# A change to a kernel

A Trainium2 kernel in Tile. Each change is traced through the code before it is run; then its result is given, and at the end why.

## The inputs

From the reference program:

~~~python
D_MODEL = 1024
BATCH = 1
SEQ = 1024
DEPTH = 1
DEC_BATCH = 8
DEC_SEQ = 1
PAST_LEN = 256
PAGE_SIZE = 128
HEAD_DIM = 64
HPG = 4
GROUPS = ((128, 1), (512, 4), (2048, 16))
N_HEADS = len(GROUPS) * HPG
ATTN_W = N_HEADS * HEAD_DIM
ATTN_OUT_W = HPG * HEAD_DIM
D_CONV = D_MODEL
CONV_K = 31
D_FF = int(math.ceil(8 * D_MODEL / 3 / 256)) * 256
D_PLE = 256
N_BUCKETS = 32
MAX_DIST = 2048
BLK = 128
EPS = 1e-6
NEG = -1e30
SCALE = HEAD_DIM ** -0.5
IN_SPLITS = (ATTN_W, 2 * ATTN_W, 3 * ATTN_W, 3 * ATTN_W + 2 * D_CONV)
IN_W = 3 * ATTN_W + 2 * D_CONV + 2 * D_MODEL
kernel_name = 'hybrid_dilated_attn_conformer_conv_decoder_step'
_drawn_inputs = setup_inputs
def setup_inputs(seed: int = 0) -> dict:
    key = jax.random.key(seed)
    ks = jax.random.split(key, 32)
    f32 = jnp.float32
    def nrm(k, shape, scale):
        return scale * jax.random.normal(k, shape, f32)
    def gain(k, shape):
        return 1.0 + 0.05 * jax.random.normal(k, shape, f32)
    cl = [min(w, PAST_LEN) for (w, _) in GROUPS]
    return {
        'x_prompt': nrm(ks[0], (BATCH, SEQ, D_MODEL), 1.0),
        'x_sample': nrm(ks[1], (DEC_BATCH, DEC_SEQ, D_MODEL), 1.0),
        'p_prompt': nrm(ks[2], (DEPTH, BATCH, SEQ, D_PLE), 1.0),
        'p_sample': nrm(ks[3], (DEPTH, DEC_BATCH, DEC_SEQ, D_PLE), 1.0),
        'cache_kv_w128': nrm(ks[4], (DEPTH, DEC_BATCH, cl[0], 2, HPG, HEAD_DIM), 1.0),
        'cache_kv_w512': nrm(ks[5], (DEPTH, DEC_BATCH, cl[1], 2, HPG, HEAD_DIM), 1.0),
        'cache_kv_w2048': nrm(ks[6], (DEPTH, DEC_BATCH, cl[2], 2, HPG, HEAD_DIM), 1.0),
        'state_conv': nrm(ks[7], (DEPTH, DEC_BATCH, CONV_K - 1, D_CONV), 0.5),
        'rel_bias': nrm(ks[8], (N_BUCKETS, N_HEADS), 0.5),
        'norm_mix_pre': gain(ks[9], (DEPTH, D_MODEL)),
        'w_in': nrm(ks[10], (DEPTH, D_MODEL, IN_W), D_MODEL ** -0.5),
        'conv_w': nrm(ks[11], (DEPTH, CONV_K, D_CONV), CONV_K ** -0.5),
        'conv_b': nrm(ks[12], (DEPTH, D_CONV), 0.02),
        'conv_ln_g': gain(ks[13], (DEPTH, D_CONV)),
        'conv_ln_b': nrm(ks[14], (DEPTH, D_CONV), 0.02),
        'w_conv_out': nrm(ks[15], (DEPTH, D_CONV, D_MODEL), D_CONV ** -0.5),
        'w_attn_out': nrm(ks[16], (DEPTH, ATTN_OUT_W, D_MODEL), ATTN_OUT_W ** -0.5),
        'w_out': nrm(ks[17], (DEPTH, D_MODEL, D_MODEL), D_MODEL ** -0.5),
        'norm_mix_post': gain(ks[18], (DEPTH, D_MODEL)),
        'norm_ffn_pre': gain(ks[19], (DEPTH, D_MODEL)),
        'w_ffn_in': nrm(ks[20], (DEPTH, D_MODEL, 2 * D_FF), D_MODEL ** -0.5),
        'w_ffn_out': nrm(ks[21], (DEPTH, D_FF, D_MODEL), D_FF ** -0.5),
        'norm_ffn_post': gain(ks[22], (DEPTH, D_MODEL)),
        'ple_norm': gain(ks[23], (DEPTH, D_MODEL)),
        'w_ple_gate': nrm(ks[24], (DEPTH, D_MODEL, D_MODEL), D_MODEL ** -0.5),
        'w_ple_proj': nrm(ks[25], (DEPTH, D_PLE, D_MODEL), D_PLE ** -0.5),
    }
def setup_inputs(seed=0):
    import zlib
    import numpy as np
    out = dict(_drawn_inputs(seed))
    spreads = {}
    factors = {'conv_ln_b': 3.47, 'ple_norm': 23.245}
    for name, (base, spread) in spreads.items():
        noise = np.random.default_rng([zlib.crc32(name.encode()), seed]).standard_normal(out[name].shape)
        drawn = base * np.exp(spread * noise) if base else spread * noise
        out[name] = jnp.asarray(drawn.astype(out[name].dtype))
    for name, factor in factors.items():
        out[name] = (out[name] * factor).astype(out[name].dtype)
    return out
~~~

## The kernel

This version passes the check below. Parts that the changes do not touch are left out, as marked.

~~~python
from collections import deque
from contextlib import ExitStack
import numpy as np
import concourse.bass as bass
import concourse.tile as tile
from concourse import mybir
from concourse._compat import with_exitstack
from concourse.masks import make_identity
F32 = mybir.dt.float32
F32R = mybir.dt.float32r
AF = mybir.ActivationFunctionType
ALU = mybir.AluOpType
AX = mybir.AxisListType
P = 128
S = 1024
NS = 8
T = S + NS
D = 1024
KT = D // P
DFF = 2816
EPS = 1e-6
NEG = -1e30
GROUPS = ((128, 1), (512, 4), (2048, 16))
CH = ((0, 384), (384, 384), (768, 264))
CW = 384
SLOT = 1056
NSLOT = 42
NRAW = 3
LOW = 0
BUD = 2.6
CYCLES = [x for i in range(6) for x in (("t", i), ("u", i + 2))]
HID = (4, 4, 4, 4, 4, 2)
@with_exitstack
def decoder_step(ctx: ExitStack, tc: tile.TileContext, ins, outs):
    nc = tc.nc
    PSUM = bass.MemoryType.PSUM
    def pool(name, bufs, space=None):
        if space is None:
            return ctx.enter_context(tc.tile_pool(name=name, bufs=bufs))
        return ctx.enter_context(tc.tile_pool(name=name, bufs=bufs, space=space))
    const = pool("const", 1)
    actp = pool("actp", NSLOT)
    rawp = pool("rawp", NRAW)
# ... lines 44 to 47 left out
    psg = pool("psg", 3, PSUM)
    psa = pool("psa", 1, PSUM)
    uid = [0]
    def nm(s):
        uid[0] += 1
        return f"{s}_{uid[0]}"
    def act(s, dt=F32):
        return actp.tile([P, SLOT], dt, tag="act", name=nm(s))
    def sc(s, shape=(P, 512)):
        return scp.tile(list(shape), F32, tag="sc", name=nm(s))
    def rl(s):
        return rlp.tile([P, CW], F32, tag="rl", name=nm(s))
    def bank():
        return psg.tile([P, 512], F32, tag="g", name=nm("g"))
    ALLM = ["m", "S0", "S1", "PT", "O"]
    mtags = deque(ALLM)
    def misc():
        nonlocal mtags
        mtags.rotate(-1)
        return psa.tile([P, 512], F32, tag=mtags[-1], name=nm("m"))
    V, A, G, TE, SY = nc.vector, nc.scalar, nc.gpsimd, nc.tensor, nc.sync
    caches = [ins["cache_kv_w128"][0], ins["cache_kv_w512"][0], ins["cache_kv_w2048"][0]]
    state = ins["state_conv"]
    xT_in, pT_in = ins["xT"], ins["pT"]
    w_in, w_conv_out, w_out = ins["w_in"], ins["w_conv_out"], ins["w_out"]
    w_ffn_in, w_ple_gate = ins["w_ffn_in"], ins["w_ple_gate"]
    w_attn_out, w_ffn_out, w_ple_proj = ins["w_attn_out"], ins["w_ffn_out"], ins["w_ple_proj"]
    yT, kTo, vTo = outs["yT"], outs["kT"], outs["vT"]
    kvs = outs["kvs"]
    cvp, cvs = outs["cvp"], outs["cvs"]
    def scratch(name, shape):
        return dram.tile(list(shape), F32, name=name)
    d_gA = scratch("d_gA", (KT, P, T))
    d_gB = scratch("d_gB", (KT, P, T))
    d_mA = scratch("d_mA", (KT, P, T))
    d_x1 = scratch("d_x1", (KT, P, T))
    d_o = scratch("d_o", (3, 2, P, S))
    d_bias = [scratch(f"d_bias{g}", (P, 4, 384)) for g in range(3)]
    d_qkv = scratch("d_qkv", (P, 3, 768))
    ident = const.tile([P, P], F32, name="ident")
    make_identity(nc, ident)
    ones1 = const.tile([P, 1], F32, name="ones1")
    V.memset(ones1, 1.0)
    onesD = const.tile([P, P], F32, name="onesD")
    V.memset(onesD, 1.0 / D)
    mhalf = const.tile([P, 4], F32, name="mhalf")
    V.memset(mhalf, -0.5)
    ysp = const.tile([P, KT, NS], F32, name="ysp")
    taps = const.tile([P, KT, 31], F32, name="taps")
    vecs = const.tile([P, 8, KT], F32, name="vecs")
    NMs = [const.tile([P, 32], F32, name=f"nm{g}") for g in range(3)]
    Ls = [const.tile([P, 32], F32, name=f"l{g}") for g in range(3)]
    osm = const.tile([P, 2, NS], F32, name="osm")
    cc = const.tile([P, 44], F32, name="cc")
    (V_MIXPRE, V_CONVB, V_LNG, V_LNB, V_MIXPOST, V_FFNPRE, V_FFNPOST, V_PLE) = range(8)
    wq = []
    wt = {}
    w_emitted = [0, 0]
    def w_cols(w, c0, nk=KT):
        wq.append((w[c0 // P], nk))
        return len(wq) - 1
    def w_rows(w, k):
        wq.append((w[k * P:(k + 1) * P, :].rearrange("p (f m) -> p f m", m=P), 8))
        return len(wq) - 1
    raws = {}
    def ensure(i):
        i = min(i, len(wq) - 1)
        while w_emitted[1] <= i:
            while w_emitted[0] < min(w_emitted[1] + NRAW, len(wq)):
                j = w_emitted[0]
                src, n = wq[j]
                r = rawp.tile([P, 8 * P], F32, tag="raw", name=nm("raw"))
                SY.dma_start(r[:, :n * P].rearrange("p (k m) -> p k m", m=P), src)
                raws[j] = r
                w_emitted[0] += 1
            j = w_emitted[1]
            r, n = raws.pop(j), wq[j][1]
            hi, lo = act("wh", F32R), act("wl", F32R)
            A.activation(hi[:, :n * P], r[:, :n * P], AF.Copy)
            V.tensor_sub(lo[:, :n * P], r[:, :n * P], hi[:, :n * P].bitcast(F32))
            wt[j] = tuple(x[:, :n * P].rearrange("p (k m) -> p k m", m=P) for x in (hi, lo))
            w_emitted[1] += 1
    def W(i):
        return wt[i]
    bg = deque()
    def pump(us):
        tc.cur_priority += LOW
        while us > 0 and bg:
            try:
                us -= next(bg[0]) or 1.0
            except StopIteration:
                bg.popleft()
        tc.cur_priority -= LOW
    chains = []
    def tick():
        for ch in list(chains):
            ch[1] -= 1
            if ch[1] <= 0:
                try:
                    ch[1] = next(ch[0])
                except StopIteration:
                    chains.remove(ch)
    def drain_bg():
        pump(10 ** 9)
    def mm3(ps, n, hi_w, lo_w, xh, xl, first, last):
        TE.matmul(ps, hi_w, xh, start=first, stop=False)
        TE.matmul(ps, hi_w, xl, start=False, stop=False)
        TE.matmul(ps, lo_w, xh, start=False, stop=last)
    def gemm_bank(wi, xs, c, nk=KT):
        t0, n = CH[c]
        ps = bank()
        sp = W(wi)
        for k in range(nk):
            xh, xl = xs[k]
            mm3(ps[:, :n], n, sp[0][:, k], sp[1][:, k],
                xh[:, t0:t0 + n], xl[:, t0:t0 + n], k == 0, k == nk - 1)
        return ps
    def gemm_bank_rows(wis, f, xs, c):
        t0, n = CH[c]
        ps = bank()
        nk = len(wis)
        for k in range(nk):
            xh, xl = xs[k]
            sp = W(wis[k])
            mm3(ps[:, :n], n, sp[0][:, f], sp[1][:, f],
                xh[:, t0:t0 + n], xl[:, t0:t0 + n], k == 0, k == nk - 1)
        return ps
    def split_to(src, hi, lo, c):
        t0, n = CH[c]
        A.activation(hi[:, t0:t0 + n], src, AF.Copy)
        V.tensor_sub(lo[:, t0:t0 + n], src, hi[:, t0:t0 + n].bitcast(F32))
    def tok_blocks(c):
        n = CH[c][1]
        return [(b, b * P, min(P, n - b * P)) for b in range((n + P - 1) // P)]
    def token_rstd(acc, c):
        ps = misc()
        for b, o, n in tok_blocks(c):
            TE.transpose(ps[:n, o:o + P], acc[:, o:o + n], ident)
        cs = colp.tile([P, 3], F32, tag="col", name=nm("cs"))
        pv = ps[:, :CW].rearrange("p (b f) -> p b f", f=P)
        if c == 2:
            V.memset(cs, 1.0)
            V.tensor_reduce(cs[:, :2], pv[:, :2], axis=AX.X, op=ALU.add)
            V.tensor_reduce(cs[:NS, 2:3], pv[:NS, 2:3], axis=AX.X, op=ALU.add)
        else:
            V.tensor_reduce(cs, pv, axis=AX.X, op=ALU.add)
        r0 = colp.tile([P, 3], F32, tag="col", name=nm("r0"))
        V.tensor_scalar(r0, cs, 1.0 / D, EPS, op0=ALU.mult, op1=ALU.add)
        r1 = colp.tile([P, 3], F32, tag="col", name=nm("r1"))
        G.tensor_tensor(r1, r0, mhalf[:, :3], op=ALU.pow)
        return r1
    def bcast_cols(r1, c):
        rb = misc()
        for b, o, n in tok_blocks(c):
            TE.matmul(rb[:, o:o + n], r1[:n, b:b + 1].to_broadcast([n, P]), ident[:n, :n],
                      start=True, stop=True)
        return rb
    class SumSq:
        def __init__(self, c, slot=False):
            self.n, self.acc = CH[c][1], [None, None]
            self.pair = act("acc") if slot else None
        def add(self, f, src):
            n, e = self.n, f % 2
            if self.acc[e] is None:
                self.acc[e] = rl("acc") if self.pair is None else self.pair[:, e * CW:(e + 1) * CW]
                A.activation(self.acc[e][:, :n], src, AF.Square)
                return
            sq = sc("sq")
            A.activation(sq[:, :n], src, AF.Square)
            (G if e else V).tensor_add(self.acc[e][:, :n], self.acc[e][:, :n], sq[:, :n])
        def total(self):
            n = self.n
            V.tensor_add(self.acc[0][:, :n], self.acc[0][:, :n], self.acc[1][:, :n])
            return self.acc[0]
    def split_alt(src, hi, lo, c, f):
        t0, n = CH[c]
        A.activation(hi[:, t0:t0 + n], src, AF.Copy)
        (G if f % 2 else V).tensor_sub(lo[:, t0:t0 + n], src, hi[:, t0:t0 + n].bitcast(F32))
    def split_scaled(src, g, hi, lo, c):
        t0, n = CH[c]
        A.activation(hi[:, t0:t0 + n], src, AF.Identity, scale=g)
        V.scalar_tensor_tensor(lo[:, t0:t0 + n], src, g, hi[:, t0:t0 + n].bitcast(F32),
                               op0=ALU.mult, op1=ALU.subtract)
    def chunk_slots(name):
        sl = [act(name) for _ in range(4)]
        return sl, [sl[f // 2][:, f % 2 * CW:(f % 2 + 1) * CW] for f in range(KT)]
    def load_chunk(sl, src, c):
        t0, n = CH[c]
        for i, s in enumerate(sl):
            SY.dma_start(s[:, :2 * CW].rearrange("p (f t) -> p f t", t=CW)[:, :, :n],
                         src[2 * i:2 * i + 2, :, t0:t0 + n].rearrange("f p t -> p f t"))
    U0 = 2304
    wi_gate, wi_a, wi_qkv = {}, {}, {}
    triples = [(g, hp) for g in range(3) for hp in range(2)]
    for i in range(2):
        wi_gate[i] = w_cols(w_in, U0 + D + i * P)
        wi_a[i] = w_cols(w_in, U0 + i * P)
    for kind, i in CYCLES:
        if kind == "u":
            wi_gate[i] = w_cols(w_in, U0 + D + i * P)
            wi_a[i] = w_cols(w_in, U0 + i * P)
        else:
            g, hp = triples[i]
# ... lines 251 to 259 left out
    for G_ in HID:
        gu = []
        for j in range(0, G_, 2):
            gu.append([(w_cols(w_ffn_in, (h0 + j + e) * P), w_cols(w_ffn_in, DFF + (h0 + j + e) * P))
                       for e in range(2)])
        wi_ff.append((gu, [w_rows(w_ffn_out, h0 + j) for j in range(G_)]))
        h0 += G_
    wi_pp = [w_rows(w_ple_proj, k) for k in range(2)]
    wi_P = [w_cols(w_ple_gate, i * P) for i in range(KT)]
    xin = {}
    def vec(v, f):
        return vecs[:, v, f:f + 1]
    def load_x(c):
        xin[c] = chunk_slots("xin")
        load_chunk(xin[c][0], xT_in, c)
    load_x(0)
    SY.dma_start(vecs, ins["vecs"])
    ensure(1)
    load_x(1)
    ensure(3)
    load_x(2)
    SY.dma_start(cc, ins["cc"])
    SY.dma_start(taps, ins["taps"])
    hs = [(act("hh", F32R), act("hl", F32R)) for _ in range(KT)]
    def first_norm(c):
        n = CH[c][1]
        xs = xin[c][1]
        sq = SumSq(c)
        for f in range(KT):
            sq.add(f, xs[f][:, :n])
        yield 1
        r1 = token_rstd(sq.total(), c)
        yield 1
        rb = bcast_cols(r1, c)
        for f in range(KT):
            hf = sc("hf")
            V.scalar_tensor_tensor(hf[:, :n], xs[f][:, :n], vec(V_MIXPRE, f), rb[:, :n],
                                   op0=ALU.mult, op1=ALU.mult)
            split_alt(hf[:, :n], hs[f][0], hs[f][1], c, f)
            if f % 4 == 3:
                yield 1
    for _ in first_norm(0):
        pass
    def setup():
        strow = [act("strow") for _ in range(2)]
        for i in range(2):
            SY.dma_start(strow[i][:120, :D], state[i * 4:(i + 1) * 4].rearrange("b t c -> (b t) c"))
        for cp in range(4):
            ps = misc()
            for e in range(2):
                for i in range(2):
                    ct = cp * 2 + e
                    TE.transpose(ps[:, (e * 2 + i) * 120:(e * 2 + i + 1) * 120],
                                 strow[i][:120, ct * P:(ct + 1) * P], ident[:120, :120])
            pr = sc("stp")
            for e in range(2):
                ct = cp * 2 + e
# ... lines 317 to 319 left out
            V.tensor_reduce(ysp[:, cp * 2:cp * 2 + 2, :],
                            pr[:, :480].rearrange("p (c b t) -> p c b t", c=2, t=30),
                            axis=AX.X, op=ALU.add)
            for e in range(2):
                ct = cp * 2 + e
                V.tensor_scalar(ysp[:, ct], ysp[:, ct], vec(V_CONVB, ct), None, op0=ALU.add)
            yield
        tab = colp.tile([33, 12], F32, tag="tab", name="tab", bufs=1)
        V.memset(tab, 1.0)
        SY.dma_start(tab[:32], ins["rel_bias"])
        for g in range(3):
            oh = sc("oh", (32, 130))
            SY.dma_start(oh, ins["oh"][:, g])
            for h in range(4):
                ps = misc()
                TE.matmul(ps[:, :130], tab[:32, g * 4 + h:g * 4 + h + 1].to_broadcast([32, P]), oh,
                          start=True, stop=True)
                r = sc("brow", (P, 384))
                G.memset(r, NEG)
# ... lines 339 to 371 left out
    sbias = const.tile([P, 64], F32, name="sbias")
    ys = [None] * KT
    ysum = [None]
    def conv(ct, z, t38):
# ... lines 376 to 395 left out
        yield 1.3
    def pos_views(dst, src, g, t0, n):
        npr = min(n, S - t0)
        if g == 0:
# ... lines 400 to 412 left out
    def stat_col(g, blk, head):
        if g == 0:
            return blk * 4 + head
        if g == 1:
            return (blk % 2) * 16 + head * 4 + blk // 2
        return (blk // 4) * 16 + head * 4 + blk % 4
    def o_view(o, g, blk):
        if g == 0:
            return o[:, blk * P:(blk + 1) * P]
        if g == 1:
            r, half = blk // 2, blk % 2
            return o[:, :S].rearrange("p (l r) -> p r l", r=4)[:, r, half * P:(half + 1) * P]
        j, r = blk // 4, blk % 4
        return o[:, :S].rearrange("p (l j i r) -> p j r i l", j=2, i=2, r=4)[:, j, r]
    def attn_steps(g, hp, qT, kT, vtok, oT, release):
        for blk in range(8):
# ... lines 429 to 431 left out
            def qk(blk=blk, prev=prev, ko=ko, st=st):
                k0 = (blk - 1) * P if prev else blk * P
                nk = 256 - ko
                sp = [psa.tile([P, 512], F32, tag=f"S{h}", name=nm("S")) for h in range(2)]
# ... lines 436 to 452 left out
            def pt(prev=prev, st=st):
                ps = psa.tile([P, 512], F32, tag="PT", name=nm("PT"))
# ... lines 455 to 466 left out
            def pv(blk=blk, prev=prev, st=st):
                ps = psa.tile([P, 512], F32, tag="O", name=nm("O"))
# ... lines 469 to 483 left out
    def attn_slot():
        new = steps.popleft() if steps else None
        if len(flight) > 1 and flight[1] is not None:
            flight[1][2]()
        if len(flight) > 1:
            flight.pop()
        if new is not None:
            new[0]()
        if flight and flight[0] is not None:
            flight[0][1]()
        flight.appendleft(new)
    def attn_busy():
        return bool(steps) or any(f is not None for f in flight)
    def qkv_out(i, j, src, dstT):
        g, hp = triples[i]
        ps = misc()
# ... lines 500 to 510 left out
    def kv_prompt_out(g, hp, dst, srcT):
        d = dst[g][hp]
        if g == 0:
            SY.dma_start(d, srcT[:, S - P:S])
        elif g == 1:
            SY.dma_start(d.rearrange("p (r l) -> p r l", r=4),
                         srcT[:, :S].rearrange("p (r l) -> p r l", r=4)[:, :, P:])
        else:
            SY.dma_start(d, srcT[:, :S])
    def to_tok(srcT, name):
        tok = act(name)
        for b0 in range(0, 8, 4):
            ps = misc()
            for e in range(4):
                TE.transpose(ps[:, e * P:(e + 1) * P], srcT[:, (b0 + e) * P:(b0 + e + 1) * P], ident)
            A.activation(tok[:, b0 * P:(b0 + 4) * P], ps, AF.Copy)
        return tok
    held = {}
    def triple_bank(i, j, c):
        g, hp = triples[i]
        t0, n = CH[c]
        if c == 0:
            held[j] = act("qkv"[j] + "T")
        ps = gemm_bank(wi_qkv[i, j], hs, c)
        for dst, src in pos_views(held[j], ps, g, t0, n):
            A.activation(dst, src, AF.Copy, scale=0.125 if j == 0 else 1.0)
    def triple_done(i):
        g, hp = triples[i]
        qT, kT, vT = held[0], held[1], held[2]
        for j in range(3):
            qkv_out(i, j, None, held[j])
        vtok = to_tok(vT, "vtok")
        kv_prompt_out(g, hp, vTo, vT)
        kv_prompt_out(g, hp, kTo, kT)
        oT = act("oT")
        attn_steps(g, hp, qT, kT, vtok, oT, None)
    ohl = []
    def sample_attention():
        qkv = act("sq")
        SY.dma_start(qkv[:, :768], d_qkv[:, 0, :])
        score = colp.tile([P, 16, 4], F32, tag="score", name="score", bufs=1)
# ... lines 552 to 555 left out
        def load_kv(qi, t):
            kt = act("skv")
            kv = kt[:, :1024].rearrange("p (s f) -> p s f", s=4)
            if qi < 2:
                SY.dma_start(kv, c0[:, qi * 4:(qi + 1) * 4, t, :])
            elif qi == 2:
                SY.dma_start(kv, c1[:, :, 0, t, :])
            else:
                SY.dma_start(kv[:, 0], c2[:, 0, t, :])
                SY.dma_start(kt[:, 256:1024], d_qkv[:, 1 + t, :])
            return kt, kv
        def qv(g):
            return qkv[:, g * 256:(g + 1) * 256].rearrange("p (s f) -> p s f", s=1)
# ... lines 569 to 583 left out
        mx = colp.tile([P, 4], F32, tag="smx", name="smx", bufs=1)
        V.tensor_reduce(mx, score.rearrange("p s h -> p h s"), axis=AX.X, op=ALU.max)
        ps = misc()
        TE.transpose(ps[:4, :P], mx, ident)
        m4 = colp.tile([4, NS], F32, tag="m4", name="m4", bufs=1)
        V.tensor_reduce(m4, ps[:4, :P].rearrange("h (b k) -> h b k", k=16), axis=AX.X, op=ALU.max)
        m4x = colp.tile([4, NS, 16], F32, tag="m4x", name="m4x", bufs=1)
        V.tensor_copy(m4x, m4.rearrange("h (b o) -> h b o", o=1).to_broadcast([4, NS, 16]))
        ps = misc()
        TE.transpose(ps[:, :4], m4x.rearrange("h b k -> h (b k)"), ident[:4, :4])
        yield
        mb = colp.tile([P, 1, 4], F32, tag="mb", name="mb", bufs=1)
# ... lines 596 to 598 left out
        l4 = colp.tile([P, 4], F32, tag="l4", name="l4", bufs=1)
        V.tensor_reduce(l4, score.rearrange("p s h -> p h s"), axis=AX.X, op=ALU.add)
        yield
        acc = act("sacc")
# ... lines 603 to 615 left out
        ps = misc()
# ... lines 617 to 621 left out
        rd = colp.tile([P, 16], F32, tag="srd", name="srd", bufs=1)
# ... lines 623 to 625 left out
    def combine():
# ... lines 627 to 631 left out
        for which, src in ((0, NMs), (1, Ls)):
# ... lines 633 to 655 left out
            if which == 0:
                M = act("cM")
# ... lines 658 to 676 left out
        fh, fl = act("fh", F32R), act("fl", F32R)
        A.activation(fh[:16, :768], fv, AF.Copy)
        V.tensor_sub(fl[:16, :768], fv, fh[:16, :768].bitcast(F32))
        for hp in range(2):
            o3 = []
            for g in range(3):
                o = act("ogl")
                SY.dma_start(o[:, :S], d_o[g, hp])
                o3.append(o)
            ovs = [o[:, :S].rearrange("p (l r) -> p r l", r=4) for o in o3]
            for rp in range(2):
                for g in range(3):
                    ps = misc()
                    for e in range(2):
                        r1 = rp * 2 + e
                        for x in (fh, fl):
                            TE.matmul(ps[:, e * 256:(e + 1) * 256],
                                      sel[:16, (hp * 4 + r1) * P:(hp * 4 + r1 + 1) * P],
                                      x[:16, g * 256:(g + 1) * 256], start=x is fh, stop=x is fl)
                    v = ovs[g][:, rp * 2:rp * 2 + 2, :]
                    V.tensor_mul(v, v, ps.rearrange("p (r l) -> p r l", r=2))
# ... lines 698 to 700 left out
            V.tensor_copy(o3[0][:, S:T], osm[:, hp])
            hi, lo = act("oh", F32R), act("ol", F32R)
            A.activation(hi[:, :T], o3[0][:, :T], AF.Copy)
            V.tensor_sub(lo[:, :T], o3[0][:, :T], hi[:, :T].bitcast(F32))
            ohl.append((hi, lo))
            yield
    mtags = deque(["m"])
    def u_banks(i, c, sig):
        t0, n = CH[c]
        ps = gemm_bank(wi_gate[i], hs, c)
        s = rl("sg")
        A.activation(s[:, :n], ps[:, :n], AF.Sigmoid)
        sig[i, c] = s
    def a_banks(i, c, sig, zs):
        t0, n = CH[c]
        if c == 0:
            z = act("z")
            G.memset(z[:, :30], 0.0)
            zs[i] = z, colp.tile([P, 38], F32, tag="t38", name=nm("t38"), bufs=4)
        z, t38 = zs[i]
        ps = gemm_bank(wi_a[i], hs, c)
        s = sig.pop((i, c))
        npr = min(n, S - t0)
        V.tensor_mul(z[:, 30 + t0:30 + t0 + npr], ps[:, :npr], s[:, :npr])
        if c < 2:
            return
        V.tensor_mul(t38, ps[:, 226:264], s[:, 226:264])
        ps = misc()
        TE.transpose(ps[:38, :P], t38, ident)
        r = sc("zrow", (38, P))
        A.activation(r, ps[:38, :P], AF.Copy)
        SY.dma_start(cvp[:, i * P:(i + 1) * P], r[:30, :])
        SY.dma_start(cvs[:, 29, i * P:(i + 1) * P], r[30:38, :])
        bg.append(conv(i, z, t38))
    def u_pair(i):
        sig, zs = {}, {}
        for c in range(3):
            ensure(wi_gate[i] + 1)
            u_banks(i, c, sig)
            pump(BUD)
        for c in range(3):
            ensure(wi_a[i] + 1)
            a_banks(i, c, sig, zs)
            attn_slot()
            pump(BUD)
    def first_pairs():
        sig, zs = {}, {}
        for c in range(3):
            if c < 2:
                chains.append([first_norm(c + 1), 0])
            for i in range(2):
                if c == 0 and i == 0:
                    ensure(wi_a[1])
                u_banks(i, c, sig)
                tick()
                if c == 2:
                    ensure(wi_a[1] + 1 + 2 * i)
                a_banks(i, c, sig, zs)
                tick()
                if c == 2:
                    ensure(wi_a[1] + 2 + 2 * i)
        while chains:
            tick()
        xin.clear()
    def triple(i):
        for j in range(3):
            for c in range(3):
                ensure(wi_qkv[i, j] + 1)
                triple_bank(i, j, c)
                attn_slot()
                pump(BUD)
        while attn_busy():
            attn_slot()
        triple_done(i)
        if i == 5:
            bg.append(sample_attention())
    first_pairs()
    bg.appendleft(setup())
    for kind, i in CYCLES:
        (u_pair if kind == "u" else triple)(i)
    while attn_busy():
        attn_slot()
    def layer_norm():
        for c in range(3):
            t0, n = CH[c]
            mb = misc()
            TE.matmul(mb[:, :n], onesD, ysum[0][:, t0:t0 + n], start=True, stop=True)
            sq = SumSq(c)
            for f in range(KT):
                yv = ys[f][:, t0:t0 + n]
                V.tensor_sub(yv, yv, mb[:, :n])
                sq.add(f, yv)
                if f % 2:
                    yield
            r1 = token_rstd(sq.total(), c)
            yield
            rb = bcast_cols(r1, c)
# ... lines 798 to 818 left out
    def swish():
        for c in range(3):
            t0, n = CH[c]
            for f in range(KT):
                split_alt(ys[f][:, t0:t0 + n], ss[f][0], ss[f][1], c, f)
                yield
    bg.append(swish())
    ensure(wi_A[1])
    for c in range(3):
        t0, n = CH[c]
        for f in range(KT):
            ga = rl("ga")
            SY.dma_start(ga[:, :n], d_gA[f, :, t0:t0 + n])
            ps = gemm_bank_rows(wi_A, f, ohl, c)
            o = sc("mA")
            V.tensor_mul(o[:, :n], ps[:, :n], ga[:, :n])
            SY.dma_start(d_mA[f, :, t0:t0 + n], o[:, :n])
            pump(1)
    drain_bg()
    def blocks(wis, fn, per):
        for b0 in range(0, len(wis), per):
            blk = wis[b0:b0 + per]
            for c in range(3):
                for e, wi in enumerate(blk):
                    if c == 0:
                        ensure(wi + (1 if e + 1 < per else 0))
                    fn(b0 + e, wi, c)
                    if c == 2:
                        ensure(blk[-1] + 1 + min(e, 3))
    mixs = [(act("mh", F32R), act("ml", F32R)) for _ in range(KT)]
    def c_bank(f, wi, c):
        t0, n = CH[c]
        gb, ma = rl("gb"), rl("ma")
        SY.dma_start(gb[:, :n], d_gB[f, :, t0:t0 + n])
        SY.dma_start(ma[:, :n], d_mA[f, :, t0:t0 + n])
        ps = gemm_bank(wi, ss, c)
        V.tensor_mul(gb[:, :n], ps[:, :n], gb[:, :n])
        V.tensor_add(gb[:, :n], gb[:, :n], ma[:, :n])
        split_to(gb[:, :n], mixs[f][0], mixs[f][1], c)
    blocks(wi_C, c_bank, 4)
    def norm_chain(c, ms, sq, v_post, d_res, v_pre, dsts, d_save):
        t0, n = CH[c]
        yield 1
        r1 = token_rstd(sq.total(), c)
        yield 1
        rb = bcast_cols(r1, c)
        sq2 = SumSq(c)
        for f in range(KT):
            mv = ms[f][:, t0:t0 + n]
            if f % 2 == 0:
                res = act("res")
                SY.dma_start(res[:, :2 * CW].rearrange("p (f t) -> p f t", t=CW)[:, :, :n],
                             d_res[f:f + 2, :, t0:t0 + n].rearrange("f p t -> p f t"))
            V.scalar_tensor_tensor(mv, mv, vec(v_post, f), rb[:, :n], op0=ALU.mult, op1=ALU.mult)
            V.tensor_add(mv, mv, res[:, f % 2 * CW:f % 2 * CW + n])
            sq2.add(f, mv)
            if d_save is not None:
                SY.dma_start(d_save[f, :, t0:t0 + n], mv)
            else:
                split_scaled(mv, vec(v_pre, f), dsts[f][0], dsts[f][1], c)
            if f % 4 == 3:
                yield 1
        r1 = token_rstd(sq2.total(), c)
        yield 1
        rb = bcast_cols(r1, c)
        if d_save is None:
            A.activation(rbs[:, t0:t0 + n], rb[:, :n], AF.Copy)
            return
        for f in range(KT):
            hf = sc("hf")
            V.scalar_tensor_tensor(hf[:, :n], ms[f][:, t0:t0 + n], vec(v_pre, f), rb[:, :n],
                                   op0=ALU.mult, op1=ALU.mult)
            split_alt(hf[:, :n], dsts[f][0], dsts[f][1], c, f)
            if f % 4 == 3:
                yield 1
    ms = [act("mo") for _ in range(KT)]
    accs = [None] * 3
    def o_bank(f, wi, c):
        t0, n = CH[c]
        if f == 0:
            accs[c] = SumSq(c)
        ps = gemm_bank(wi, mixs, c)
        A.activation(ms[f][:, t0:t0 + n], ps[:, :n], AF.Copy)
        accs[c].add(f, ms[f][:, t0:t0 + n])
        tick()
        if f == KT - 1:
            chains.append([norm_chain(c, ms, accs[c], V_MIXPOST, xT_in, V_FFNPRE, mixs, d_x1), 0])
    blocks(wi_O, o_bank, 8)
    h2 = mixs
    def cache_copies():
        for g in range(3):
            Lg = caches[g].shape[1]
            for b in range(NS):
                tc.keep_in_program_order(
                    SY.dma_start(kvs[g][b, :Lg - 1].rearrange("s t h d -> s (t h d)"),
                                 caches[g][b, 1:].rearrange("s t h d -> s (t h d)")))
                yield 4
        for b in range(NS):
            tc.keep_in_program_order(SY.dma_start(cvs[b, :29, :], state[b, 1:, :]))
            yield 4
    chains.append([cache_copies(), 40])
    hid = [(act("uh", F32R), act("ul", F32R)) for _ in range(4)]
    fac = [act("fa") for _ in range(KT)]
    def gu_pair(pi, e, wg, wu, c):
        t0, n = CH[c]
        ps = gemm_bank(wg, h2, c)
        tick()
        s = sc("sl")
        A.activation(s[:, :n], ps[:, :n], AF.Silu)
        ps = gemm_bank(wu, h2, c)
        tick()
        V.tensor_mul(s[:, :n], ps[:, :n], s[:, :n])
        hh, hl = hid[pi * 2 + e]
        split_to(s[:, :n], hh, hl, c)
    def ffn_out(gi, wo, f, c):
        t0, n = CH[c]
        ps = gemm_bank_rows(wo, f, hid[:len(wo)], c)
        fv = fac[f][:, t0:t0 + n]
        if gi == 0:
            V.tensor_copy(fv, ps[:, :n])
        else:
            V.tensor_add(fv, fv, ps[:, :n])
        if f % 2:
            tick()
    for gi, (gu, wo) in enumerate(wi_ff[:-1]):
        for pi, pairs in enumerate(gu):
            nxt = gu[pi + 1][0][0] if pi + 1 < len(gu) else wo[0]
            for c in range(3):
                for e, (wg, wu) in enumerate(pairs):
                    if c == 0:
                        ensure(wu + (1 if e == 0 else 0))
                    gu_pair(pi, e, wg, wu, c)
                    if c == 2:
                        ensure(nxt + 2 * e + 1)
        ensure(wo[-1])
        for c in range(3):
            for f in range(KT):
                ffn_out(gi, wo, f, c)
        ensure(wo[-1] + 3)
    gu, wo = wi_ff[-1]
    gi = len(wi_ff) - 1
    def last_hidden(c):
        for e, (wg, wu) in enumerate(gu[0]):
            ensure(wu + 1)
            gu_pair(0, e, wg, wu, c)
    def last_out(c):
        ensure(wo[-1])
        accs[c] = SumSq(c)
        for f in range(KT):
            ffn_out(gi, wo, f, c)
            t0, n = CH[c]
            accs[c].add(f, fac[f][:, t0:t0 + n])
        chains.append([norm_chain(c, fac, accs[c], V_FFNPOST, d_x1, V_PLE, h2, None), 0])
    rbs = act("rbs")
    last_hidden(0)
    for c in range(3):
        if c < 2:
            last_hidden(c + 1)
        last_out(c)
    pTs = []
    def load_p():
        for k in range(2):
            pin = act("pin")
            SY.dma_start(pin[:, :T], pT_in[k])
            h, l = act("pTh", F32R), act("pTl", F32R)
            A.activation(h[:, :T], pin[:, :T], AF.Copy)
            V.tensor_sub(l[:, :T], pin[:, :T], h[:, :T].bitcast(F32))
            pTs.append((h, l))
    load_p()
    def p_bank(f, wi, c):
        t0, n = CH[c]
        ps = gemm_bank(wi, h2, c)
        tick()
        g = sc("pg")
        V.tensor_mul(g[:, :n], ps[:, :n], rbs[:, t0:t0 + n])
        A.activation(g[:, :n], g[:, :n], AF.Sigmoid)
        ps = gemm_bank_rows(wi_pp, f, pTs, c)
        V.tensor_mul(g[:, :n], g[:, :n], ps[:, :n])
        yv = fac[f][:, t0:t0 + n]
        V.tensor_add(yv, yv, g[:, :n])
        SY.dma_start(yT[f, :, t0:t0 + n], yv)
    blocks(wi_P, p_bank, 4)
def _t5_bucket(dist):
    n_b, max_d = 32, 2048
    dist = np.asarray(dist).astype(np.int32)
    ex = n_b // 2
    d = np.maximum(dist, 1).astype(np.float32)
    large = ex + np.floor(np.log(d / ex) / np.log(max_d / ex) * (n_b - ex)).astype(np.int32)
    large = np.minimum(large, n_b - 1)
    return np.where(dist < ex, dist, large).astype(np.int32)
def _constants():
    oh = np.zeros((32, 3, 130), np.float32)
    for g, (win, dil) in enumerate(GROUPS):
        for i in range(129):
            oh[int(_t5_bucket((128 - i) * dil)), g, i] = 1.0
    ohs = np.zeros((33, 16, P), np.float32)
    for kc in range(16):
        for s in range(16):
            if s < 8:
                j, dil = 128 - (kc * 8 + s), 1
            elif s < 12:
                j, dil = 64 - (kc * 4 + s - 8), 4
            elif s == 12:
                j, dil = 16 - kc, 16
            else:
                j, dil = 0, 1
            for b in range(NS):
                ohs[int(_t5_bucket(j * dil)), s, b * 16 + kc] = 1.0
                if s > 12 and kc:
                    ohs[32, s, b * 16 + kc] = NEG
    cc = np.zeros((P, 44), np.float32)
# ... lines 1030 to 1039 left out
_INS = ['x_prompt', 'x_sample', 'p_prompt', 'p_sample', 'cache_kv_w128', 'cache_kv_w512', 'cache_kv_w2048',
# ... lines 1041 to 1043 left out
_TILED = ('w_in', 'w_conv_out', 'w_out', 'w_ffn_in', 'w_ple_gate')
_VECS = ('norm_mix_pre', 'conv_b', 'conv_ln_g', 'conv_ln_b', 'norm_mix_post', 'norm_ffn_pre',
         'norm_ffn_post', 'ple_norm')
_OUTS = {'yT': (KT, P, T), 'kT0': (2, P, 128), 'kT1': (2, P, 512), 'kT2': (2, P, 1024),
# ... lines 1048 to 1066 left out
def _rows(k, v, g):
    n = k.shape[2]
    r = np.stack([k.reshape(256, n).T, v.reshape(256, n).T], 1)
    if g == 1:
        r = r.reshape(4, n // 4, 2, 256).swapaxes(0, 1)
    elif g == 2:
        r = r.reshape(2, 4, 2, n // 16, 2, 256).transpose(3, 0, 2, 1, 4, 5)
    return np.ascontiguousarray(r).reshape(1, 1, n, 2, 4, 64)
def kernel(**inputs):
# ... lines 1076 to 1080 left out
    arrays, ins, outs = {}, {}, {}
    for name, a in laid.items():
        arrays[f"in_{name}_dram"] = a
        ins[name] = nc.dram_tensor(f"in_{name}_dram", a.shape, mybir.dt.from_np(a.dtype), kind="ExternalInput").ap()
    for name, shape in _OUTS.items():
        outs[name] = nc.dram_tensor(f"out_{name}_dram", shape, F32, kind="ExternalOutput").ap()
# ... lines 1087 to 1097 left out
~~~

## The check

Each version is built for the chip and then run in the instruction-level simulator with its race detector on. The run must end, and the outputs must be finite and agree with the reference within bounds. A version can fail by a data race, a semaphore race, a deadlock, NaN or inf, wrong values, a read of memory that it has not written, or a refusal by the build. The simulator fills memory that was never written with NaN and refuses most reads of bytes that still belong to an earlier tile. Tile gives a tile its slot at its first write; tiles of one tag take their slots in the order in which the code first writes them, while other ready work may be reordered; a deadlock over slots is found when the kernel is built. The race detector takes semaphore waits and drains, with what follows from them, as order. Queue order serves between TensorE's matmuls and transposes, except in the row-tile case below; on another engine it does not order a compute instruction's write after an earlier compute instruction's read, whatever the distance. It also counts as data races, when nothing orders them, two engines on one PSUM bank and 32-partition quadrant, reads included; two matmuls from different row tiles of one tiling mode into one bank and quadrant; and two Pool instructions in which different Q7 cores both read or both write the same 16 partitions, the cores being counted from each operand's start partition. A wait on an engine's compute instruction covers its earlier compute instructions. Most reads of SBUF or PSUM bytes last written under another tensor's name are refused, padding included.

## Change 1, to the kernel above

~~~diff
--- before.py
+++ after.py
@@ -28,6 +28,8 @@
 NRAW = 3
 LOW = 0
 BUD = 2.6
+RATE = 0.7
+POOLX = True
 CYCLES = [x for i in range(6) for x in (("t", i), ("u", i + 2))]
 HID = (4, 4, 4, 4, 4, 2)
 @with_exitstack
@@ -81,6 +83,7 @@
     d_gB = scratch("d_gB", (KT, P, T))
     d_mA = scratch("d_mA", (KT, P, T))
     d_x1 = scratch("d_x1", (KT, P, T))
+    d_pp = scratch("d_pp", (KT, P, T))
     d_o = scratch("d_o", (3, 2, P, S))
     d_bias = [scratch(f"d_bias{g}", (P, 4, 384)) for g in range(3)]
     d_qkv = scratch("d_qkv", (P, 3, 768))
@@ -138,15 +141,17 @@
             except StopIteration:
                 bg.popleft()
         tc.cur_priority -= LOW
-    chains = []
-    def tick():
-        for ch in list(chains):
-            ch[1] -= 1
-            if ch[1] <= 0:
+    chains = deque()
+    def tick(us):
+        if chains:
+            ch = chains[0]
+            ch[1] += us * RATE
+            while ch[1] > 0:
                 try:
-                    ch[1] = next(ch[0])
+                    ch[1] -= next(ch[0])
                 except StopIteration:
-                    chains.remove(ch)
+                    chains.popleft()
+                    break
     def drain_bg():
         pump(10 ** 9)
     def mm3(ps, n, hi_w, lo_w, xh, xl, first, last):
@@ -214,7 +219,7 @@
                 return
             sq = sc("sq")
             A.activation(sq[:, :n], src, AF.Square)
-            (G if e else V).tensor_add(self.acc[e][:, :n], self.acc[e][:, :n], sq[:, :n])
+            (G if e and POOLX else V).tensor_add(self.acc[e][:, :n], self.acc[e][:, :n], sq[:, :n])
         def total(self):
             n = self.n
             V.tensor_add(self.acc[0][:, :n], self.acc[0][:, :n], self.acc[1][:, :n])
@@ -222,7 +227,7 @@
     def split_alt(src, hi, lo, c, f):
         t0, n = CH[c]
         A.activation(hi[:, t0:t0 + n], src, AF.Copy)
-        (G if f % 2 else V).tensor_sub(lo[:, t0:t0 + n], src, hi[:, t0:t0 + n].bitcast(F32))
+        (G if f % 2 and POOLX else V).tensor_sub(lo[:, t0:t0 + n], src, hi[:, t0:t0 + n].bitcast(F32))
     def split_scaled(src, g, hi, lo, c):
         t0, n = CH[c]
         A.activation(hi[:, t0:t0 + n], src, AF.Identity, scale=g)
@@ -272,8 +277,9 @@
     def load_x(c):
         xin[c] = chunk_slots("xin")
         load_chunk(xin[c][0], xT_in, c)
+    SY.dma_start(vecs, ins["vecs"])
     load_x(0)
-    SY.dma_start(vecs, ins["vecs"])
+    ensure(0)
     ensure(1)
     load_x(1)
     ensure(3)
@@ -287,19 +293,36 @@
         sq = SumSq(c)
         for f in range(KT):
             sq.add(f, xs[f][:, :n])
-        yield 1
+            yield 0.3
         r1 = token_rstd(sq.total(), c)
-        yield 1
+        yield 1.5
         rb = bcast_cols(r1, c)
         for f in range(KT):
             hf = sc("hf")
             V.scalar_tensor_tensor(hf[:, :n], xs[f][:, :n], vec(V_MIXPRE, f), rb[:, :n],
                                    op0=ALU.mult, op1=ALU.mult)
             split_alt(hf[:, :n], hs[f][0], hs[f][1], c, f)
-            if f % 4 == 3:
-                yield 1
-    for _ in first_norm(0):
-        pass
+            yield 0.8
+    rb0 = rl("rb0")
+    def start_norm():
+        xs = xin[0][1]
+        for f in range(KT):
+            split_scaled(xs[f], vec(V_MIXPRE, f), hs[f][0], hs[f][1], 0)
+        sq = SumSq(0)
+        for f in range(KT):
+            sq.add(f, xs[f])
+        yield 1
+        r1 = token_rstd(sq.total(), 0)
+        yield 1
+        rb = bcast_cols(r1, 0)
+        A.activation(rb0, rb[:, :CW], AF.Copy)
+    def start_again():
+        xs = xin[0][1]
+        for f in range(KT):
+            hf = sc("hf")
+            V.scalar_tensor_tensor(hf[:, :CW], xs[f], vec(V_MIXPRE, f), rb0, op0=ALU.mult, op1=ALU.mult)
+            split_alt(hf[:, :CW], hs[f][0], hs[f][1], 0, f)
+            yield 0.8
     def setup():
         strow = [act("strow") for _ in range(2)]
         for i in range(2):
@@ -705,13 +728,17 @@
             ohl.append((hi, lo))
             yield
     mtags = deque(["m"])
-    def u_banks(i, c, sig):
+    def u_banks(i, c, sig, rb=None):
         t0, n = CH[c]
         ps = gemm_bank(wi_gate[i], hs, c)
         s = rl("sg")
-        A.activation(s[:, :n], ps[:, :n], AF.Sigmoid)
+        if rb is not None:
+            V.tensor_mul(s[:, :n], ps[:, :n], rb)
+            A.activation(s[:, :n], s[:, :n], AF.Sigmoid)
+        else:
+            A.activation(s[:, :n], ps[:, :n], AF.Sigmoid)
         sig[i, c] = s
-    def a_banks(i, c, sig, zs):
+    def a_banks(i, c, sig, zs, rb=None):
         t0, n = CH[c]
         if c == 0:
             z = act("z")
@@ -721,6 +748,8 @@
         ps = gemm_bank(wi_a[i], hs, c)
         s = sig.pop((i, c))
         npr = min(n, S - t0)
+        if rb is not None:
+            V.tensor_mul(s, s, rb)
         V.tensor_mul(z[:, 30 + t0:30 + t0 + npr], ps[:, :npr], s[:, :npr])
         if c < 2:
             return
@@ -745,22 +774,39 @@
             pump(BUD)
     def first_pairs():
         sig, zs = {}, {}
-        for c in range(3):
-            if c < 2:
-                chains.append([first_norm(c + 1), 0])
+        ch = start_norm()
+        next(ch)
+        order = [(i, k) for i in range(2) for k in range(2)]
+        held = {}
+        for n_, (i, k) in enumerate(order):
+            ensure(n_)
+            if n_ < 2:
+                next(ch, None)
+            if k == 0:
+                u_banks(i, 0, sig, rb0)
+            else:
+                a_banks(i, 0, sig, zs, rb0)
+            if n_ == 1:
+                for _ in ch:
+                    pass
+                chains.append([first_norm(1), 0])
+            if n_ > 1:
+                tick(5)
+        ensure(wi_a[1])
+        chains.append([start_again(), 0])
+        chains.append([first_norm(2), 0])
+        for c in range(1, 3):
             for i in range(2):
-                if c == 0 and i == 0:
-                    ensure(wi_a[1])
                 u_banks(i, c, sig)
-                tick()
+                tick(5)
                 if c == 2:
                     ensure(wi_a[1] + 1 + 2 * i)
                 a_banks(i, c, sig, zs)
-                tick()
+                tick(5)
                 if c == 2:
                     ensure(wi_a[1] + 2 + 2 * i)
         while chains:
-            tick()
+            tick(5)
         xin.clear()
     def triple(i):
         for j in range(3):
@@ -858,9 +904,8 @@
     blocks(wi_C, c_bank, 4)
     def norm_chain(c, ms, sq, v_post, d_res, v_pre, dsts, d_save):
         t0, n = CH[c]
-        yield 1
         r1 = token_rstd(sq.total(), c)
-        yield 1
+        yield 4
         rb = bcast_cols(r1, c)
         sq2 = SumSq(c)
         for f in range(KT):
@@ -874,12 +919,12 @@
             sq2.add(f, mv)
             if d_save is not None:
                 SY.dma_start(d_save[f, :, t0:t0 + n], mv)
+                yield 1.3
             else:
                 split_scaled(mv, vec(v_pre, f), dsts[f][0], dsts[f][1], c)
-            if f % 4 == 3:
-                yield 1
+                yield 1.8
         r1 = token_rstd(sq2.total(), c)
-        yield 1
+        yield 3
         rb = bcast_cols(r1, c)
         if d_save is None:
             A.activation(rbs[:, t0:t0 + n], rb[:, :n], AF.Copy)
@@ -889,8 +934,7 @@
             V.scalar_tensor_tensor(hf[:, :n], ms[f][:, t0:t0 + n], vec(v_pre, f), rb[:, :n],
                                    op0=ALU.mult, op1=ALU.mult)
             split_alt(hf[:, :n], dsts[f][0], dsts[f][1], c, f)
-            if f % 4 == 3:
-                yield 1
+            yield 0.8
     ms = [act("mo") for _ in range(KT)]
     accs = [None] * 3
     def o_bank(f, wi, c):
@@ -900,7 +944,7 @@
         ps = gemm_bank(wi, mixs, c)
         A.activation(ms[f][:, t0:t0 + n], ps[:, :n], AF.Copy)
         accs[c].add(f, ms[f][:, t0:t0 + n])
-        tick()
+        tick(n / 100)
         if f == KT - 1:
             chains.append([norm_chain(c, ms, accs[c], V_MIXPOST, xT_in, V_FFNPRE, mixs, d_x1), 0])
     blocks(wi_O, o_bank, 8)
@@ -912,24 +956,24 @@
                 tc.keep_in_program_order(
                     SY.dma_start(kvs[g][b, :Lg - 1].rearrange("s t h d -> s (t h d)"),
                                  caches[g][b, 1:].rearrange("s t h d -> s (t h d)")))
-                yield 4
+                yield
         for b in range(NS):
             tc.keep_in_program_order(SY.dma_start(cvs[b, :29, :], state[b, 1:, :]))
-            yield 4
-    chains.append([cache_copies(), 40])
+            yield
+    copies = cache_copies()
     hid = [(act("uh", F32R), act("ul", F32R)) for _ in range(4)]
     fac = [act("fa") for _ in range(KT)]
     def gu_pair(pi, e, wg, wu, c):
         t0, n = CH[c]
         ps = gemm_bank(wg, h2, c)
-        tick()
+        tick(n / 100)
         s = sc("sl")
         A.activation(s[:, :n], ps[:, :n], AF.Silu)
         ps = gemm_bank(wu, h2, c)
-        tick()
         V.tensor_mul(s[:, :n], ps[:, :n], s[:, :n])
         hh, hl = hid[pi * 2 + e]
         split_to(s[:, :n], hh, hl, c)
+        tick(n / 100 - 1)
     def ffn_out(gi, wo, f, c):
         t0, n = CH[c]
         ps = gemm_bank_rows(wo, f, hid[:len(wo)], c)
@@ -938,8 +982,6 @@
             V.tensor_copy(fv, ps[:, :n])
         else:
             V.tensor_add(fv, fv, ps[:, :n])
-        if f % 2:
-            tick()
     for gi, (gu, wo) in enumerate(wi_ff[:-1]):
         for pi, pairs in enumerate(gu):
             nxt = gu[pi + 1][0][0] if pi + 1 < len(gu) else wo[0]
@@ -950,6 +992,8 @@
                     gu_pair(pi, e, wg, wu, c)
                     if c == 2:
                         ensure(nxt + 2 * e + 1)
+                    elif gi:
+                        next(copies, None)
         ensure(wo[-1])
         for c in range(3):
             for f in range(KT):
@@ -957,6 +1001,7 @@
         ensure(wo[-1] + 3)
     gu, wo = wi_ff[-1]
     gi = len(wi_ff) - 1
+    rbs = act("rbs")
     def last_hidden(c):
         for e, (wg, wu) in enumerate(gu[0]):
             ensure(wu + 1)
@@ -969,31 +1014,40 @@
             t0, n = CH[c]
             accs[c].add(f, fac[f][:, t0:t0 + n])
         chains.append([norm_chain(c, fac, accs[c], V_FFNPOST, d_x1, V_PLE, h2, None), 0])
-    rbs = act("rbs")
     last_hidden(0)
     for c in range(3):
         if c < 2:
             last_hidden(c + 1)
         last_out(c)
-    pTs = []
-    def load_p():
-        for k in range(2):
-            pin = act("pin")
-            SY.dma_start(pin[:, :T], pT_in[k])
-            h, l = act("pTh", F32R), act("pTl", F32R)
-            A.activation(h[:, :T], pin[:, :T], AF.Copy)
-            V.tensor_sub(l[:, :T], pin[:, :T], h[:, :T].bitcast(F32))
-            pTs.append((h, l))
-    load_p()
+    def pp_chunk(c):
+        t0, n = CH[c]
+        pin, h, l = act("pin"), act("pTh", F32R), act("pTl", F32R)
+        pv, hv, lv = (x[:, :2 * CW].rearrange("p (k t) -> p k t", t=CW)[:, :, :n] for x in (pin, h, l))
+        SY.dma_start(pv, pT_in[:, :, t0:t0 + n].rearrange("k p t -> p k t"))
+        A.activation(hv, pv, AF.Copy)
+        V.tensor_sub(lv, pv, hv.bitcast(F32))
+        ensure(wi_pp[1])
+        for f in range(KT):
+            ps = bank()
+            for k in range(2):
+                sp = W(wi_pp[k])
+                mm3(ps[:, :n], n, sp[0][:, f], sp[1][:, f], hv[:, k], lv[:, k], k == 0, k == 1)
+            o = rl("pp")
+            A.activation(o[:, :n], ps[:, :n], AF.Copy)
+            SY.dma_start(d_pp[f, :, t0:t0 + n], o[:, :n])
+            tick(n / 400)
+    for c in range(3):
+        pp_chunk(c)
     def p_bank(f, wi, c):
         t0, n = CH[c]
+        pp = rl("ppr")
+        SY.dma_start(pp[:, :n], d_pp[f, :, t0:t0 + n])
         ps = gemm_bank(wi, h2, c)
-        tick()
+        tick(n / 100 - 1)
         g = sc("pg")
         V.tensor_mul(g[:, :n], ps[:, :n], rbs[:, t0:t0 + n])
         A.activation(g[:, :n], g[:, :n], AF.Sigmoid)
-        ps = gemm_bank_rows(wi_pp, f, pTs, c)
-        V.tensor_mul(g[:, :n], g[:, :n], ps[:, :n])
+        V.tensor_mul(g[:, :n], g[:, :n], pp[:, :n])
         yv = fac[f][:, t0:t0 + n]
         V.tensor_add(yv, yv, g[:, :n])
         SY.dma_start(yT[f, :, t0:t0 + n], yv)
~~~

### Trace

1. The hunks in order:
 - Constants `RATE = 0.7` and `POOLX = True` are added.
 - A DRAM scratch `d_pp` of (8, 128, 1032) is added.
 - `chains` becomes a deque, and `tick(us)` advances only `chains[0]`, by credit.
 - `SumSq.add` and `split_alt` gain `and POOLX`.
 - The `vecs` load moves before `load_x(0)`, and `ensure(0)` is added.
 - `first_norm` gets finer yields. `rb0` (tag `rl`), `start_norm` and `start_again` are new.
 - `u_banks` and `a_banks` take an optional `rb`.
 - `first_pairs` is rewritten around `order` and three chains.
 - `norm_chain` gets new yield costs.
 - `o_bank`, `gu_pair` and `ffn_out` tick differently, and the cache copies leave the chains.
 - `rbs = act("rbs")` moves up. `load_p` becomes `pp_chunk`, which goes through `d_pp` (tags `act`, `g`, `rl`).
 - `p_bank` reads `d_pp` instead of doing the second GEMM.

2. `POOLX` is True, so `G if e and POOLX else V` picks the same engine as before. `vecs` is a constant tile with one DMA writer, and moving that load earlier only puts it further ahead of its readers. `ensure(0)` followed by `ensure(1)` splits the same weights as `ensure(1)` alone. These three hunks close here.

3. Semantics of `tick`: each call does `ch[1] += us * RATE`, then runs a generator segment while the credit is positive, subtracting the yielded value after the segment. A segment is therefore emitted once the total credit exceeds the sum of all earlier yields. On StopIteration the chain is popped and its leftover credit is lost; the next chain waits for the next tick. Nothing in `tick` or `gemm_bank` makes a consumer wait until the chain has emitted its writes. Tile takes dependencies from the order in which the code issues accesses, so a read issued before its write is not held for that write.

4. `start_norm` against its first consumer. The segments are:
 - (a) the eight `split_scaled` calls and `sq.add`, then `yield 1`;
 - (b) `token_rstd`, then `yield 1`;
 - (c) `bcast_cols` and `A.activation(rb0, rb[:, :CW], AF.Copy)`.

 In `first_pairs`, `next(ch)` before the loop runs (a). At `n_ = 0`, `if n_ < 2: next(ch, None)` runs (b) and stops at the second yield. Then `k == 0` gives `u_banks(0, 0, sig, rb0)`, which issues `V.tensor_mul(s[:, :n], ps[:, :n], rb)`. At `n_ = 1`, `next(ch, None)` runs (c).

5. Does anything write `rb0` before `n_ = 0` reads it? `rb0 = rl("rb0")` only creates the tile. The one printed writer is the activation in (c), issued a whole iteration later. The tile has no first write, hence no contents of its own, when the multiply by it is issued. The left-out lines cannot help: `rb0` is named only in `start_norm`, `start_again` and `first_pairs`, which are all printed. This suspicion leads to a read of unwritten memory. The later `for _ in ch: pass` at `n_ = 1` comes too late for it.

6. The rest of that path: at `n_ = 1`, `a_banks(0, 0, sig, zs, rb0)` follows (c), so `rb0` has been issued by then. In `a_banks`, `V.tensor_mul(s, s, rb)` covers 384 columns, which is `CH[0]` in full. The algebra holds: the gate is scaled before its sigmoid, and the value is scaled through `s`. VectorE takes `ps` from PSUM and `rb` from SBUF, one PSUM input, which is within the Trainium skill's PSUM page. Only the order is at fault here.

7. `first_norm(1)` against `u_banks(0, 1)`. The costs are 8 × 0.3 = 2.4, then 1.5, then 0.8 per f. The write of `hs[f]` for chunk 1 is issued when the credit exceeds 3.9 + 0.8f, so f = 7 needs more than 9.5. The chain is appended at `n_ = 1`, and `tick(5)` runs at `n_ = 2` and `n_ = 3`, giving 2 × 3.5 = 7.0. Emitted: f = 0 to 3 (thresholds 3.9 to 6.3). f = 4 needs 7.1 and is missing. The loop `for c in range(1, 3)` then starts with `u_banks(0, 1)`, whose GEMM reads columns 384 to 767 of `hs[0..7]`.

8. What do `hs[4..7]` hold in those columns? Only chunk 0 was written (`split_scaled(..., 0)`), so columns 384 and up have no writer yet. The `act` first writes so far are 12 `xin`, 8 weight and 16 `hs` tiles, 36 of 42 slots, and two `z` tiles. The slots are therefore fresh and hold the simulator's NaN fill. This is a second read of unwritten bytes, independent of the first.

9. `first_norm(2)` sits third in the deque. After `u_banks(0, 1)`, the first `tick(5)` brings `first_norm(1)` to 10.5, past the f = 7 threshold of 9.5 and past its end at 10.3, so it pops. Three `tick(5)` calls (10.5) remain in c = 1. `start_again` costs 6.4 and takes two of them, leaving 3.5 for `first_norm(2)`. Its first write of `hs` needs more than 3.9. So `u_banks(0, 2)` reads chunk 2 of every `hs` tile before any write, the same fault once more.

10. `norm_chain` in the mixing stage. Costs before the f = 7 write are 4 + 10.4 + 3 + 5.6 = 23.0, and the end is at 23.8. In `o_bank`, c = 1 gives 8 × 2.688 = 21.5, so chain 0 pops on the second tick of c = 2. Chain 1 then gets 6 × 1.848 = 11.09, plus 2 × 4.676 from `gu_pair` at c = 0, which makes 20.44. f = 4 needs 20.6. `gu_pair` at c = 1 reads `h2[4..7]` while they still hold the `mixs` values, which are stale but finite. Chain 2 has only 4.676 when c = 2 of the first pair begins, so that chunk is wholly stale. This would be wrong values if the run got there.

11. Other places:
 - `d_pp`: `pp_chunk` writes every (f, c) before `p_bank` reads it under the same name, so it closes on `SY.dma_start(d_pp[f, :, t0:t0 + n], o[:, :n])`.
 - The views `hv[:, k]` are within 2 × 384 = 768 of 1056 columns.
 - `copies` has 32 items. The `elif gi` calls number 4 per pair of tiles, with 2 pairs for each of four groups, so 32 calls cover all of them.

12. Weighing: the `rb0` read in `u_banks(0, 0)` is issued before its only write on every schedule, because the generator's segment count fixes it. It is met first, in the first GEMM of the kernel. The `hs` reads of unwritten columns follow and are equally certain. The stale `h2` reads come later still. NaN in the outputs would be a consequence of the first two, but the direct fault is reading a tile nobody has written. The forecast is a failure by a read of unwritten memory.

Verdict before the run: it reads memory that it has not written, or goes out of bounds (chance of passing: 3 in 100).

### Result

The version deadlocked.

~~~text
DeadlockException: Deadlock detected!
Tile raw_225_1323 (needed by I-1324, InstDMACopy from kernel.py::123) is waiting for a slot of tag 'raw' of pool 'rawp' (bufs=3); all of that tag's slots are held by raw_136_733, raw_142_772, raw_216_1227.
Tile m_125_678 (needed by I-679, InstMatmult from kernel.py::758) is waiting for a slot of tag 'm' of pool 'psa' (bufs=1); all of that tag's slots are held by m_116_625.
Tile g_172_944 (needed by I-945, InstMatmult from kernel.py::158) is waiting for a slot of tag 'g' of pool 'psg' (bufs=3); all of that tag's slots are held by g_134_706, g_139_739, g_163_896.
If the tiles on a line above must be live at the same time, raise bufs= for their tag or give some of them another tag.
  line 1143, in kernel: with _tile.TileContext(nc) as tc:
~~~

## Trying a fix

m_125_678 is the transpose tile of a_banks(0, 2); the holder m_116_625 is rb of first_norm(2). The tick(5) after u_banks(0, 2) emits bcast_cols and f = 0 to 3, then stops at `yield 0.8`, so a_banks calls misc() while f = 4 to 7 have not read rb. Their hf tiles have tag sc, after zrow, which reads m_125: a cycle on one m slot. The finer yields with credit set it off; the g and raw waits likely follow. A repair must finish first_norm(2) before c = 2, which also closes step 9. Steps 5, 8 and 10 are the same slip: a chain behind its reader. Waits belong at the consumers. In last_out, queued chains would also pile up rl accumulators, so the previous chain must finish first.

~~~diff
--- before.py
+++ after.py
@@ -781,6 +781,6 @@
         for n_, (i, k) in enumerate(order):
             ensure(n_)
-            if n_ < 2:
-                next(ch, None)
+            for _ in ch:
+                pass
             if k == 0:
                 u_banks(i, 0, sig, rb0)
@@ -794,7 +794,11 @@
                 tick(5)
         ensure(wi_a[1])
+        while chains:
+            tick(5)
         chains.append([start_again(), 0])
         chains.append([first_norm(2), 0])
         for c in range(1, 3):
+            while c == 2 and chains:
+                tick(5)
             for i in range(2):
                 u_banks(i, c, sig)
@@ -987,4 +991,6 @@
             nxt = gu[pi + 1][0][0] if pi + 1 < len(gu) else wo[0]
             for c in range(3):
+                while len(chains) > 2 - c:
+                    tick(5)
                 for e, (wg, wu) in enumerate(pairs):
                     if c == 0:
@@ -1008,4 +1014,6 @@
             gu_pair(0, e, wg, wu, c)
     def last_out(c):
+        while chains:
+            tick(5)
         ensure(wo[-1])
         accs[c] = SumSq(c)
~~~

No misc() call now falls between bcast_cols and its last reader, and every norm chain is emitted before its chunk is read. By program order at most four rl tiles and 41 of 42 act tiles are live from the mixing stage on. Chain 2 of the last stage ends inside the first four p_bank calls, before its chunk is read. The remaining risks are the unprinted rl and sc counts and the new three-dimensional views in pp_chunk; a pass is likelier than not. Chance of passing: 80 in 100.

The patched version passed the check.

The run confirms the patch as a whole, in the simulator and not on a chip. It cures the fault but gives up part of the pacing: each wait issues the rest of a chain at once, in `last_out(2)` a whole norm chain, and `rb0` is issued ahead of the first GEMM. For the deadlock alone, "must finish `first_norm(2)` before c = 2" is too strict: finishing it before the `misc()` of `a_banks(0, 2)` would remove that cycle. It is the read of `hs` in `u_banks(0, 2)` that needs the chain finished before c = 2. No run tested the `last_out` wait alone; "must finish first" guesses at the left-out `rl` buffer count. `p_bank` still has no wait of its own and relies on credit.

## Why change 1 failed

The deciding rule comes from the check: tiles of one tag are first written in code order. The remaining `hf` tiles therefore wait behind `zrow`, even though their data does not depend on it.

Before the change, `first_norm(2)` needed four segments for its writes, and the four ticks of c = 1, one segment each, issued them all. In c = 1 `a_banks` returns before `misc()`, so no transpose could fall inside.

On a chip. The build stops while the instructions are being ordered, so no program exists and nothing reaches a chip.

The trace in hindsight. Step 9 had the deciding place: `first_norm(2)` holds 3.5 credit when c = 2 begins. It stopped at the `hs` reads and did not carry the credit one tick on, across `a_banks(0, 2)`. No step looked at `mtags = deque(["m"])`, at `psa` with one buffer, or at the tag `sc` that `zrow` shares with `hf`.

Step 12 ranked the `rb0` read as met first. A slot deadlock is found while building, before any simulated read, so that ranking was wrong.

The recounted credits of steps 7, 9 and 10 stand. The early reads of `rb0`, `hs` and `h2` are real orderings in the code, but their outcome was not run. The patched version removes all three: it issues the `rb0` write before `u_banks`, finishes the chains before chunks 1 and 2 of `hs` are read, and finishes the chain of each chunk before `gu_pair` reads that chunk of `h2`.

To carry over. When a change re-paces a generator that holds a tile across a yield, and the tag of that tile can run out of slots, as one with a single buffer does, list every tile of that tag, and of the tags its remaining steps allocate, that other code first writes between the two segments.
